# Two-layer sequence encoder with seven-product (Strassen–Winograd) feed-forward blocks

A Trainium2 kernel in Tile, and a series of changes to it. Each change is traced through the code, then its result is given.

The kernel normalises a 1,088-column activation, runs a gating and pooling mixer, a feed-forward block, a convolution mixer, a second feed-forward block and a final norm. Every matrix operand outside the norm sums is split into a high and a low part, and `mm3` adds three products per operand pair in PSUM. Each feed-forward block computes a 2×2 block product with seven products: `form` builds the weight sums, `forms_of_x` and the steps of `STEPS1` build the activation sums, `Hidden` reloads and splits the stored ones, and `products` accumulates them in PSUM pairs A, B and C. Weights queued by `plan` are prepared ahead by `ahead` into six `W` slots, and deferred work in `beside` is emitted between products. Tracked tile dependencies order the engines, and each tag's `bufs` count limits how many of its tiles are live.

## The inputs

The reference program's inputs, by name, type and shape:

~~~text
x_prompt: float32 [1, 1024, 1024]
x_sample: float32 [1, 64, 1024]
state_pool: float32 [1, 1, 15, 512]
state_conv_c: float32 [1, 1, 30, 512]
state_conv_d: float32 [1, 1, 2, 512]
norm_mix_g: float32 [2, 1024]
norm_ffn_g: float32 [2, 1024]
final_norm_g: float32 [1024]
w_in_even: float32 [1, 1024, 1536]
w_out_even: float32 [1, 1024, 1024]
a_w_s: float32 [1, 8, 128, 128]
a_b_s: float32 [1, 8, 128]
a_ln_g: float32 [1, 512]
a_ln_b: float32 [1, 512]
b_pool_w: float32 [1, 4, 128, 128]
b_scale: float32 [1, 512]
w_in_odd: float32 [1, 1024, 2560]
w_out_odd: float32 [1, 1024, 1024]
c_conv_w: float32 [1, 31, 512]
c_conv_b: float32 [1, 512]
c_ln_g: float32 [1, 512]
c_ln_b: float32 [1, 512]
d_conv_w: float32 [1, 3, 512]
w_ff1: float32 [2, 1024, 4096]
w_ff2: float32 [2, 4096, 1024]
~~~

## The kernel

This version passes the check below.

~~~python
from contextlib import ExitStack, nullcontext
import numpy as np
import concourse.bacc as bacc
import concourse.bass as bass
import concourse.tile as tile
from concourse import mybir
from concourse._compat import with_exitstack
from concourse.bass_utils import run_bass_kernel_spmd
F32 = mybir.dt.float32
F32R = mybir.dt.float32r
AF = mybir.ActivationFunctionType
ALU = mybir.AluOpType
P = 128
D = 1024
SEQ = 1024
DEC = 64
T = SEQ + DEC
KT = D // P
DFF = 4096
EPS = 1e-6
CH = [(0, 364), (364, 726), (726, 1088)]
NQ = 272
NH = 2 * NQ
C4 = [(NQ * i, NQ * i + NQ) for i in range(4)]
CW = 512
HB, HC, HD = 15, 30, 2
O_G = 0
O_BS = O_G + 5 * KT
O_CB = O_BS + 4
O_LG = O_CB + 4
O_LB = O_LG + 4
O_CW = O_LB + 4
O_DW = O_CW + 4 * 31
O_COR = O_DW + 4 * 3
NPAR = O_COR + 4 * 16
def segs(a, b, halo):
    out = []
    if a < SEQ:
        e = min(b, SEQ)
        out.append((0, halo + a, e - a))
    if b > SEQ:
        s = max(a, SEQ)
        out.append((s - a, 2 * halo + s, b - s))
    return out
@with_exitstack
def encoder(ctx, tc, ins, outs):
    nc = tc.nc
    act, dve, gp, pe, dma = nc.scalar, nc.vector, nc.gpsimd, nc.tensor, nc.sync
    pool = ctx.enter_context(tc.tile_pool(name="sb", bufs=1))
    uid = [0]
    stage, opened = {}, {}
    def open_side(side):
        close_side(side)
        uid[0] += 1
        es = ExitStack()
        p = es.enter_context(tc.tile_pool(name=f"{side}{uid[0]}", bufs=1, side=side, reuse_waits="tile"))
        opened[side] = es, p
    def close_side(side):
        if side in opened:
            opened.pop(side)[0].close()
    def open_psum(name, pairs):
        if stage:
            stage["exit"].close()
        es = stage["exit"] = ExitStack()
        stage["pairs"] = pairs
        stage["ps"] = es.enter_context(
            tc.tile_pool(name=f"ps{name}", bufs=1, space=bass.MemoryType.PSUM, reuse_waits="tile")
        )
    RIGHT = {"P1", "P2", "t", "raw", "FA", "vr", "sq", "RAW", "e", "cin", "dd", "wide", "yt"}
    LEFT = {"Q1", "Q2", "FB", "vl", "h", "cc"}
    def sb(shape, dt, tag, bufs):
        uid[0] += 1
        p = opened["right"][1] if tag in RIGHT else opened["left"][1] if tag in LEFT else pool
        return p.tile(shape, dt, tag=tag, bufs=bufs, name=f"{tag}_{uid[0]}")
    def p1():
        return sb([P, T], F32R, "P1", 8)
    def p2():
        return sb([P, T], F32R, "P2", 8)
    def q1(dt=F32R, n=T):
        return sb([P, n], dt, "Q1", 8)
    def q2(dt=F32R, n=T):
        return sb([P, n], dt, "Q2", 8)
    def tmp():
        return sb([P, 392], F32, "t", 7)
    def vr(n=NH):
        return sb([P, n], F32, "vr", 4)
    def vl(n=NH):
        return sb([P, n], F32, "vl", 4)
    turn = [0]
    def vs():
        turn[0] += 1
        return vl() if turn[0] % 2 else vr()
    def square_tile(n=NH):
        return sb([P, n], F32, "sq", 1)
    def raw_tile(n):
        if state["form"]:
            return sb([P, n], F32, "RAW", 2)
        return sb([P, n], F32, "raw", 2)
    def xs(n=T, dt=F32):
        return sb([P, n], dt, "X", 8)
    def psum():
        uid[0] += 1
        return stage["ps"].tile([P, 512], F32, tag="ps", bufs=5, name=f"ps_{uid[0]}")
    def psum3():
        uid[0] += 1
        return stage["ps"].tile([P, 1536], F32, tag="ps3", bufs=1, name=f"ps3_{uid[0]}")
    def pair():
        uid[0] += 1
        return stage["ps"].tile([P, 2, 512], F32, tag="pp", bufs=stage["pairs"], name=f"pp_{uid[0]}")
    epst = sb([P, 1], F32, "eps", 1)
    dve.memset(epst, EPS)
    warm = sb([P, 1], F32, "warm", 1)
    act.activation(warm, epst, AF.Copy)
    par = sb([P, NPAR], F32, "par", 1)
    ones = sb([P, P], F32, "ones", 1)
    dve.memset(ones, 1.0 / D)
    onec = sb([P, P], F32, "onec", 1)
    dve.memset(onec, 1.0 / CW)
    half = sb([P, 1], F32, "half", 1)
    dve.memset(half, -0.5)
    def col(o):
        return par[:, o : o + 1]
    def split(hi, lo, src):
        act.activation(hi, src, AF.Copy)
        dve.tensor_tensor(lo, src, hi.bitcast(F32), ALU.subtract)
    queue = []
    state = {"made": 0, "form": False}
    begun = set()
    made = {}
    SLOTS = 6
    def wslot(name, shape):
        uid[0] += 1
        return pool.tile(shape, F32R, tag="W", bufs=SLOTS, name=f"{name}_{uid[0]}")
    def plan(key, src, kind):
        queue.append((key, src, kind))
    def unit(src):
        raw = raw_tile(1024)
        wd = src.shape[1]
        dma.dma_start(out=raw[:, :wd], in_=src)
        if wd == 512:
            w = wslot("W", [P, 2, 512])
            hi, lo = w[:, 0], w[:, 1]
        else:
            hi, lo = wslot("Wh", [P, 1024]), wslot("Wl", [P, 1024])
        split(hi[:, :wd], lo[:, :wd], raw[:, :wd])
        return hi, lo
    four = {}
    def form(key, blocks):
        f = key[-1]
        n = blocks.shape[2]
        if f == 0:
            four["raw"], four["e"] = (sb([P, b, 512], F32, t, m)[:, :, :n] for b, t, m in ((4, "RAW", 2), (1, "e", 1)))
            dma.dma_start(out=four["raw"], in_=blocks)
        raw, e = four["raw"], four["e"]
        a11, a12, a22, a21 = (raw[:, i : i + 1] for i in range(4))
        into = {1: (e, a21, a22), 2: (e, e, a11), 4: (a11, a11, a21), 5: (e, e, a12)}.get(f)
        if into is not None:
            dve.tensor_tensor(*into, ALU.add)
        w = wslot("W", [P, 2, 512])
        split(w[:, 0:1, :n], w[:, 1:2, :n], (a11, e, e, a12, a11, e, a22)[f])
        return w
    def slots(src, kind):
        return 2 if kind == "w" and src.shape[1] == 1024 else 1
    def ahead(n):
        while state["made"] < len(queue):
            key, src, kind = queue[state["made"]]
            if kind == "stage":
                if key not in begun:
                    return
                state["made"] += 1
                continue
            if sum(s for s, _ in made.values()) + slots(src, kind) > n:
                return
            state["made"] += 1
            made[key] = (slots(src, kind), unit(src) if kind == "w" else form(key, src))
    def take(key, depth=4):
        while key not in made:
            n = len(made)
            ahead(sum(s for s, _ in made.values()) + 2)
            assert len(made) > n, key
        got = made.pop(key)[1]
        ahead(depth)
        return got
    def mm3(ps, pairs, first=True, last=True):
        n = len(pairs)
        for i, (lh, ll, rh, rl) in enumerate(pairs):
            s, e = first and i == 0, last and i == n - 1
            pe.matmul(ps, ll, rh, start=s, stop=False)
            pe.matmul(ps, lh, rl, start=False, stop=False)
            pe.matmul(ps, lh, rh, start=False, stop=e)
    def unit_pairs(w, h, c, ks, chunks=CH):
        a, b = chunks[c]
        return [
            (w[0][:, k * P : (k + 1) * P], w[1][:, k * P : (k + 1) * P], h[0][k][:, a:b], h[1][k][:, a:b])
            for k in ks
        ]
    def width(c):
        return CH[c][1] - CH[c][0]
    acc = sb([P, T], F32, "acc", 1)
    def add_square(at, x, first, eng=dve):
        n = x.shape[1]
        if first:
            act.activation(at, x, AF.Square)
        else:
            sq = tmp()
            act.activation(sq[:, :n], x, AF.Square)
            eng.tensor_tensor(at, at, sq[:, :n], ALU.add)
    def rsqrt_of(ps, n, r):
        a = tmp()
        act.activation(r, ps[:, :n], AF.Abs_reciprocal_sqrt, bias=epst)
        dve.scalar_tensor_tensor(out=a[:, :n], in0=ps[:, :n], scalar=EPS, in1=r, op0=ALU.add, op1=ALU.mult)
        dve.scalar_tensor_tensor(out=a[:, :n], in0=a[:, :n], scalar=-0.5, in1=r, op0=ALU.mult, op1=ALU.mult)
        dve.scalar_tensor_tensor(out=r, in0=a[:, :n], scalar=1.5, in1=r, op0=ALU.add, op1=ALU.mult)
        return r
    def rms(a, b):
        ps = psum()
        pe.matmul(ps[:, : b - a], ones, acc[:, a:b], start=True, stop=True)
        return rsqrt_of(ps, b - a, acc[:, a:b])
    def gain(h, k, x, gi, a, b):
        g = col(O_G + gi * KT + k)
        hi, lo = h[0][k][:, a:b], h[1][k][:, a:b]
        act.activation(hi, x, AF.Copy, scale=g)
        dve.scalar_tensor_tensor(out=lo, in0=x, scalar=g, in1=hi.bitcast(F32), op0=ALU.mult, op1=ALU.subtract)
    def rms_half(c, t):
        ps = pair()
        a = c * NH
        r = acc[:, a : a + NH].rearrange("p (h t) -> p h t", h=2)
        for i in range(2):
            pe.matmul(ps[:, i, :NQ], ones, r[:, i], start=True, stop=True)
        ps, t = ps[:, :, :NQ], halves(t)
        act.activation(r, ps, AF.Abs_reciprocal_sqrt, bias=epst)
        dve.scalar_tensor_tensor(out=t, in0=ps, scalar=EPS, in1=r, op0=ALU.add, op1=ALU.mult)
        dve.scalar_tensor_tensor(out=t, in0=t, scalar=-0.5, in1=r, op0=ALU.mult, op1=ALU.mult)
        dve.scalar_tensor_tensor(out=r, in0=t, scalar=1.5, in1=r, op0=ALU.add, op1=ALU.mult)
        return acc[:, a : a + NH]
    def halves(t):
        return t.rearrange("p (h t) -> p h t", h=2)
    for g in (3, 2, 1, 0):
        plan(("b", g), ins["wb"][g], "w")
    for m in range(4):
        plan(("u", m), ins["wu"][m], "w")
    MS = [m for k in range(4) for m in (k, k + 4)]
    for m in MS:
        plan(("o0", m), ins["wo0"][m], "w")
    for m in MS:
        plan(("o0b", m), ins["wo0"][m][:, 512:], "w")
    for m in MS:
        plan(("o0a", m), ins["wo0"][m][:, :512], "w")
    STEPS1 = [(0, (0,)), (1, (0,)), (0, (1,)), (1, (1,))] + [(i, (0, 1)) for i in range(2, 16)]
    STEPS2 = [(2, 0, 2, (2,)), (3, 0, 3, (3,)), (1, 0, 1, ()), (0, 0, 4, (4,))]
    STEPS2 += [((w - 4) % 4, w - 4, w, (w,)) for w in range(5, 16)]
    STEPS2 = [(*s, (0, 1)) for s in STEPS2]
    STEPS2 += [(j, 12 + j, 16, (), (c,)) for c in (1, 0) for j in range(4)]
    def plan_ff(layer):
        plan(f"f{layer}", None, "stage")
        for s, (i, _) in enumerate(STEPS1):
            src = ins[f"wf1_{layer}"][i].rearrange("p (b c) -> p b c", b=4)
            for f in range(7):
                plan(("f1", layer, s, f), src, "form")
        for s, (j, a, b, _, _) in enumerate(STEPS2):
            src = ins[f"wf2_{layer}"][j, :, :, a * P : b * P].rearrange("b p c -> p b c")
            for f in range(7):
                plan(("f2", layer, s, f), src, "form")
    plan_ff(0)
    plan("m1", None, "stage")
    for j in range(4):
        plan(("cg", j), ins["wi1"][4 + j], "w")
        plan(("ca", j), ins["wi1"][j], "w")
    for j in range(4):
        plan(("dc", j), ins["wi1"][12 + j], "w")
        plan(("dx", j), ins["wi1"][16 + j], "w")
        plan(("db", j), ins["wi1"][8 + j], "w")
    for m in MS:
        plan(("o1d", m), ins["wo1d"][m], "w")
    for c in range(2):
        for m in MS:
            plan(("o1c", c, m), ins["wo1c"][m], "w")
    plan_ff(1)
    open_psum("m0", 0)
    open_side("right")
    open_side("left")
    h = ([p1() for _ in range(KT)], [p2() for _ in range(KT)])
    def load_piece(a, b, tiles, per):
        x0 = []
        for k0 in range(0, KT, per):
            n = min(per, KT - k0)
            t = tiles()[:, : n * (b - a)].rearrange("p (k t) -> p k t", k=n)
            dma.dma_start(out=t, in_=ins["xT"][k0 : k0 + n, :, a:b].rearrange("k p t -> p k t"))
            x0.append(t)
        return x0
    def gains(x0, a, b):
        for k, xk in enumerate(t[:, k] for t in x0 for k in range(t.shape[1])):
            gain(h, k, xk, 0, a, b)
    def squares(x0, a, b, eng=gp):
        for t in x0:
            act.activation(t, t, AF.Square)
        s = [t[:, k] for t in x0 for k in range(t.shape[1])]
        eng.tensor_tensor(acc[:, a:b], s[0], s[1], ALU.add)
        for xk in s[2:]:
            eng.tensor_tensor(acc[:, a:b], acc[:, a:b], xk, ALU.add)
    PIECES = [(0, 128), (128, 256), (256, 384), (384, 736), (736, T)]
    dma.dma_start(out=par, in_=ins["par"])
    wv, wvr = [], []
    for i in range(4):
        wvr.append(xs(1024))
        dma.dma_start(out=wvr[i], in_=ins["wv"][i])
        if i == 0:
            x0 = [load_piece(*PIECES[0], lambda: xs(1024), KT)]
    x0.append(load_piece(*PIECES[1], lambda: xs(1024), KT))
    x0.append(load_piece(*PIECES[2], lambda: xs(1024), KT))
    lnab = xs(1024)
    dma.dma_start(out=lnab, in_=ins["lnab"])
    x0.append(load_piece(*PIECES[3], lambda: q1(F32), 3))
    for i in range(4):
        wv.append((q2(n=1024), q2(n=1024)))
        split(*wv[i], wvr[i])
        if i == 0:
            gains(x0[0], *PIECES[0])
    squares(x0[0], *PIECES[0])
    vt = []
    vps = [None] * 9
    def v_product(t):
        ps = vps[t] = psum()
        o = min(t * P, T - P)
        pick = lambda hk: hk[:, o : o + P]
        mm3(
            ps,
            [
                (
                    pick(h[0][k]),
                    pick(h[1][k]),
                    wv[k // 2][0][:, (k % 2) * 512 : (k % 2 + 1) * 512],
                    wv[k // 2][1][:, (k % 2) * 512 : (k % 2 + 1) * 512],
                )
                for k in range(KT)
            ],
        )
    vrt = [None] * 9
    def v_ms(t):
        o = min(t * P, T - P)
        ms = psum()
        pe.matmul(ms[:, :1], acc[:, o : o + P], ones[:, :1], start=True, stop=True)
        rt = vrt[t] = sb([P, 1], F32, "rt", 4)
        dve.tensor_scalar(out=rt, in0=ms[:, :1], scalar1=EPS, scalar2=1.0, op0=ALU.add, op1=ALU.mult)
        gp.tensor_tensor(rt, rt, half, ALU.pow)
    def v_norms(t):
        ps, rt = vps[t], vrt[t]
        g = sb([P, 512], F32, "raw", 2)
        act.activation(g, ps, AF.Gelu_apprx_tanh, scale=rt)
        st = sb([P, 6], F32, "st", 1)
        dve.bn_stats(st, g)
        mv = sb([P, 2], F32, "mv", 2)
        dve.bn_aggr(mv, st)
        rs = sb([P, 1], F32, "rs", 1)
        gp.tensor_scalar(out=rs, in0=mv[:, 1:2], scalar1=EPS, scalar2=1.0, op0=ALU.add, op1=ALU.mult)
        gp.tensor_tensor(rs, rs, half, ALU.pow)
        dve.scalar_tensor_tensor(
            out=g, in0=g, scalar=mv[:, 0:1], in1=lnab[:, :512], op0=ALU.subtract, op1=ALU.mult
        )
        dve.scalar_tensor_tensor(out=g, in0=g, scalar=rs, in1=lnab[:, 512:], op0=ALU.mult, op1=ALU.add)
        if t == 8:
            dma.dma_start(out=outs["v_s"], in_=g[P - DEC :, :])
        vv = q1(F32R, 1024)
        split(vv[:, :512], vv[:, 512:], g)
        vt.append(vv)
    def gating(blks):
        j = DEC if blks[0] == 8 else P
        p3 = psum3()
        for hp in range(4):
            ps = p3[:, 512 * hp : 512 * hp + 512] if hp < 3 else psum()
            p4 = ps.rearrange("p (b h i) -> p b h i", b=2, h=2)
            for bi, blk in enumerate(blks):
                vh = vt[blk][P - j :, hp * P : (hp + 1) * P]
                vl = vt[blk][P - j :, 512 + hp * P : 512 + (hp + 1) * P]
                wh, wl = (w[:, 2 * hp : 2 * hp + 2, :] for w in ((wsh3, wsl3) if j == P else wss3))
                mm3(p4[:, bi, :, :j], [(vh, vl, wh, wl)])
            nb = len(blks)
            o = blks[0] * P
            for q in range(2):
                r = slice(64 * q, 64 * q + 64)
                dve.tensor_tensor(
                    mix[hp][r, o : o + nb * j].rearrange("p (b i) -> p b i", b=nb),
                    p4[r, :nb, q, :j],
                    bsb[r, hp * P : hp * P + j].unsqueeze(1).to_broadcast([64, nb, j]),
                    ALU.add,
                )
    v_product(0)
    v_ms(0)
    gains(x0[1], *PIECES[1])
    squares(x0[1], *PIECES[1])
    v_product(1)
    gains(x0[2], *PIECES[2])
    v_ms(1)
    v_norms(0)
    squares(x0[2], *PIECES[2])
    v_product(2)
    gains(x0[3], *PIECES[3])
    v_ms(2)
    v_norms(1)
    v_product(3)
    squares(x0[3], *PIECES[3])
    bsb = xs(512)
    dma.dma_start(out=bsb, in_=ins["bsb"])
    wsh, wsl = xs(1024, F32R), xs(1024, F32R)
    wsr = sb([P, 8, P], F32, "raw", 2)
    dma.dma_start(out=wsr, in_=ins["wsT"])
    wsh3 = wsh.rearrange("p (h i) -> p h i", h=8)
    wsl3 = wsl.rearrange("p (h i) -> p h i", h=8)
    x0.append(load_piece(*PIECES[4], lambda: q1(F32), 3))
    v_norms(2)
    gains(x0[4], *PIECES[4])
    dve.memset(wsr[64:128, :, 0:64], 0.0)
    split(wsh3, wsl3, wsr)
    v_product(4)
    v_ms(3)
    v_ms(4)
    v_norms(3)
    squares(x0[4], *PIECES[4], dve)
    mix = [xs() for _ in range(4)]
    gating((0, 1))
    v_product(5)
    v_norms(4)
    wss = [wslot("Wh", [P, 1024]), wslot("Wl", [P, 1024])]
    wss3 = [w[P - DEC :, : 8 * DEC].rearrange("p (h i) -> p h i", h=8) for w in wss]
    wsr = sb([P, 8, DEC], F32, "raw", 2)
    dma.dma_start(out=wsr[P - DEC :], in_=ins["wsT"][:DEC, :, :DEC])
    split(wss3[0], wss3[1], wsr[P - DEC :])
    gating((2, 3))
    v_product(6)
    v_ms(5)
    v_norms(5)
    ahead(4)
    v_product(7)
    v_ms(6)
    v_norms(6)
    gating((4, 5))
    v_product(8)
    v_ms(7)
    v_norms(7)
    v_ms(8)
    v_norms(8)
    between = [lambda: gating((6, 7)), lambda: gating((8,))]
    pw = xs(1024, F32R)
    pwr = sb([P, 512], F32, "raw", 2)
    dma.dma_start(out=pwr, in_=ins["pw"])
    split(pw[:, :512], pw[:, 512:], pwr)
    NE = 2 * HB + T
    def pool_in(g):
        w = take(("b", g))
        z = q1(F32, NE)
        dve.memset(z[:, :HB], 0.0)
        dma.dma_start(out=z[:, HB + SEQ : 2 * HB + SEQ], in_=ins["spT"][g])
        for c, (a, b) in enumerate(CH):
            ps = psum()
            mm3(ps[:, : b - a], unit_pairs(w, h, c, range(KT)))
            if between and (g == 3 or c == 0):
                between.pop(0)()
            if g == 3:
                rms(a, b)
            for s, o, n in segs(a, b, HB):
                dve.tensor_tensor(z[:, o : o + n], ps[:, s : s + n], acc[:, a + s : a + s + n], ALU.mult)
        dma.dma_start(out=outs["pool_p"][g], in_=z[:, SEQ : SEQ + HB])
        dma.dma_start(out=outs["pool_s"][g], in_=z[:, NE - HB :])
        s, step = z, 1
        for i in range(g + 1):
            lo_ = 2 * step - 1
            nx = q1(F32, NE)
            dve.tensor_tensor(nx[:, lo_:], s[:, lo_:], s[:, lo_ - step : NE - step], ALU.add)
            s, step = nx, 2 * step
        dve.tensor_tensor(s[:, HB : HB + 16], s[:, HB : HB + 16], par[:, O_COR + 16 * g : O_COR + 16 * g + 16], ALU.mult)
        pl = q1(F32)
        for o, e, n in segs(0, T, HB):
            dve.scalar_tensor_tensor(
                out=pl[:, o : o + n], in0=s[:, e : e + n], scalar=1.0 / step, in1=z[:, e : e + n],
                op0=ALU.mult, op1=ALU.subtract,
            )
        ph, pl2 = q1(), q1()
        split(ph, pl2, pl)
        return ph, pl2
    yb = [None] * 4
    def pool_out(g, pp):
        yb[g] = (q2(), q2())
        for c, (a, b) in enumerate(CH):
            ps = psum()
            n = b - a
            wsl_ = slice(g * P, (g + 1) * P)
            mm3(ps[:, :n], [(pw[:, wsl_], pw[:, 512 + g * P : 512 + (g + 1) * P], pp[0][:, a:b], pp[1][:, a:b])])
            hi, lo = yb[g][0][:, a:b], yb[g][1][:, a:b]
            act.activation(hi, ps[:, :n], AF.Copy, scale=col(O_BS + g))
            dve.scalar_tensor_tensor(
                out=lo, in0=ps[:, :n], scalar=col(O_BS + g), in1=hi.bitcast(F32), op0=ALU.mult, op1=ALU.subtract
            )
    parts = [None] * 4
    for g in (3, 2, 1, 0):
        parts[g] = pool_in(g)
        if g < 3:
            between.append(lambda g=g: pool_out(g + 1, parts[g + 1]))
    between.append(lambda: pool_out(0, parts[0]))
    ya = []
    def u_tile(m):
        w = take(("u", m))
        ya.append((q1(), q1()))
        for c, (a, b) in enumerate(CH):
            ps = psum()
            n = b - a
            mm3(ps[:, :n], unit_pairs(w, h, c, range(KT)))
            if between and c == 0:
                between.pop(0)()
            u = tmp()
            dve.tensor_tensor(u[:, :n], ps[:, :n], acc[:, a:b], ALU.mult)
            act.activation(u[:, :n], u[:, :n], AF.Gelu_apprx_tanh)
            dve.tensor_tensor(mix[m][:, a:b], mix[m][:, a:b], u[:, :n], ALU.mult)
            split(ya[m][0][:, a:b], ya[m][1][:, a:b], mix[m][:, a:b])
    for m in range(4):
        u_tile(m)
    x = []
    def load_x(src):
        x.clear()
        for m in range(KT):
            xm = xs()
            dma.dma_start(out=xm, in_=src[m])
            x.append(xm)
    beside = []
    def aside(n=1):
        for _ in range(n):
            if beside:
                beside.pop(0)()
    PLACE = [0, 1, 2, 3, 5, 4, 6]
    FF = {}
    def open_first():
        open_side("right")
        state["form"] = True
        for k in range(4):
            FF[0, k] = sb([P, 7, 2, NQ], F32R, "FA", 4)
    def open_second():
        open_side("left")
        vl()
        for k in (3, 2, 0, 1):
            FF[1, k] = sb([P, 7, 2, NQ], F32R, "FB", 4)
    def less(o, p, q):
        dve.scalar_tensor_tensor(out=o, in0=p, scalar=-1.0, in1=q, op0=ALU.mult, op1=ALU.subtract)
    def forms_of_x(layer, k, c):
        a = c * NH
        g = lambda k: col(O_G + (2 * layer + 1) * KT + k)
        b = []
        def put(f, n, src):
            t = FF[c, k][:, f : f + n]
            split(t[:, :, 0], t[:, :, 1], src)
        def gains_():
            for i in range(2):
                b.append(halves(vr()))
                act.activation(b[i], halves(x[k + 4 * i][:, a : a + NH]), AF.Copy, scale=g(k + 4 * i))
            b.extend([halves(vr()), halves(vr())])
        def first():
            y1, y2, u, w = b
            dve.tensor_tensor(u[:, 0], y1[:, 0], y1[:, 1], ALU.subtract)
            dve.tensor_tensor(w[:, 0], y2[:, 1], y1[:, 1], ALU.subtract)
            put(0, 1, y1[:, 0:1])
        def second():
            y1, y2, u, w = b
            less(u[:, 1], u[:, 0], y2[:, 1])
            put(3, 2, y2)
        def third():
            y1, y2, u, w = b
            less(w[:, 1], u[:, 1], y2[:, 0])
            put(1, 2, u)
        return [gains_, first, second, third, lambda: put(5, 2, b[3])]
    def add_out(m, c, w, t, ks):
        a = c * NH
        ps = pair()
        for i in range(2):
            o = a + i * NQ
            mm3(
                ps[:, i, :NQ],
                [
                    (
                        w[0][:, q * P : (q + 1) * P],
                        w[1][:, q * P : (q + 1) * P],
                        t[0][k][:, o : o + NQ],
                        t[1][k][:, o : o + NQ],
                    )
                    for q, k in ks
                ],
            )
        xm = halves(x[m][:, a : a + NH])
        dve.tensor_tensor(xm, xm, ps[:, :, :NQ], ALU.add)
    def add_squares(m, c):
        a = c * NH
        at, xm = acc[:, a : a + NH], x[m][:, a : a + NH]
        if m == 0:
            act.activation(at, xm, AF.Square)
        else:
            sq = square_tile()
            act.activation(sq, xm, AF.Square)
            gp.tensor_tensor(at, at, sq, ALU.add)
    def last_parts(layer, c, weights, t, ks):
        later = []
        for m in MS:
            add_out(m, c, weights(m), t, ks)
            aside(2)
            add_squares(m, c)
            aside(1)
            if m >= 4:
                (beside if c == 0 else later).extend(forms_of_x(layer, m - 4, c))
        aside(len(beside))
        beside.extend(later)
    load_x(ins["xT"])
    open_psum("f0", 4)
    open_first()
    begun.add("f0")
    mixed = [t[0] for t in ya + yb], [t[1] for t in ya + yb]
    last_parts(0, 0, lambda m: take(("o0", m)), mixed, [(k, k) for k in (4, 5, 6, 7, 0, 1, 2, 3)])
    for i, m in enumerate(MS):
        add_out(m, 1, take(("o0b", m), 5), mixed, [(k - 4, k) for k in range(4, 8)])
        if i == 1:
            rms_half(0, vr())
    last_parts(0, 1, lambda m: take(("o0a", m), 5), mixed, [(k, k) for k in range(4)])
    drp = ctx.enter_context(tc.tile_pool(name="dr", bufs=1, space=bass.MemoryType.DRAM))
    xd = [drp.tile([P, T], F32, tag=f"xd{m}", name=f"xd{m}") for m in range(KT)]
    def feed_forward(layer, done):
        open_second()
        hd = [drp.tile([7, P, NH], F32, tag=f"hd{layer}_{i}", name=f"hd{layer}_{i}") for i in range(16)]
        def products(key, cs, n, rows):
            bank = {}
            for f, (name, first) in enumerate(
                (("A", True), ("B", True), ("A", False), ("C", True), ("A", False), ("B", False), ("A", False))
            ):
                if first:
                    bank[name] = pair()
                w = take((*key, f), 5)
                for c in cs:
                    ps = bank[name][:, c, :NQ]
                    for q in range(n):
                        lh, ll = w[:, 0, q * P : q * P + P], w[:, 1, q * P : q * P + P]
                        t = FF[c, rows[q]][:, PLACE[f]]
                        hi, lo = t[:, 0], t[:, 1]
                        s, e = first and q == 0, q == n - 1
                        pe.matmul(ps, ll, hi, start=s, stop=False, skip_group_check=True)
                        pe.matmul(ps, lh, lo, start=False, stop=False, skip_group_check=True)
                        pe.matmul(ps, lh, hi, start=False, stop=e, skip_group_check=True)
                yield f, bank[name][:, cs[0] : cs[-1] + 1, :NQ]
                aside(2)
        class Hidden:
            def __init__(self, i, buffer=vs):
                self.i, self.buffer = i, buffer
            def form(self, f):
                t = self.buffer()
                dma.dma_start(out=t, in_=hd[self.i][f])
                for c in range(2):
                    to = FF[c, self.i % 4][:, PLACE[f]]
                    split(to[:, 0], to[:, 1], t[:, c * NQ : c * NQ + NQ])
        factor = acc.rearrange("p (c h t) -> p c h t", c=2, h=2)
        for s, (i, cs) in enumerate(STEPS1):
            last = Hidden(0, vr) if s == len(STEPS1) - 1 else None
            if s == 2:
                aside(len(beside))
            z = {k: halves(vl() if last or s < 2 else vs()) for k in (0, 3, 1, 2)}
            for f, ps in products(("f1", layer, s), cs, 4, range(4)):
                v = {k: t[:, cs[0] : cs[-1] + 1] for k, t in z.items()}
                def keep(g, k):
                    dst = hd[i][g].rearrange("p (h t) -> p h t", h=2)[:, cs[0] : cs[-1] + 1]
                    dma.dma_start(out=dst, in_=v[k])
                def square(k, src):
                    r = factor[:, cs[0] : cs[-1] + 1, k % 2]
                    op = ALU.max if k < 2 else ALU.min
                    dve.scalar_tensor_tensor(out=v[k], in0=src, scalar=0.0, in1=r, op0=op, op1=ALU.mult)
                    act.activation(v[k], v[k], AF.Square)
                if f < 3:
                    act.activation(v[(0, 3, 1)[f]], ps, AF.Copy)
                elif f < 6:
                    k = (0, 3, 1)[f - 3]
                    dve.tensor_tensor(v[k], v[k], ps, ALU.add)
                    square(k, v[k])
                else:
                    square(2, ps)
                if f == 3:
                    keep(0, 0)
                if f == 4:
                    keep(5, 3)
                if f == 5:
                    dve.tensor_tensor(v[0], v[0], v[1], ALU.subtract)
                    keep(1, 0)
                    dve.tensor_tensor(v[1], v[3], v[1], ALU.subtract)
                    keep(4, 1)
                if f == 6:
                    keep(3, 2)
                    less(v[3], v[0], v[3])
                    keep(2, 3)
                    less(v[2], v[3], v[2])
                    keep(6, 2)
                if s == 1 and f == 1:
                    rms_half(1, square_tile())
                if last:
                    last.form(f)
        nxt = [Hidden(1)]
        for f in range(7):
            nxt[0].form(f)
        xv = [t.rearrange("p (c h t) -> p c h t", c=2, h=2) for t in x]
        started = set()
        for s, (j, lo, hi, make, cs) in enumerate(STEPS2):
            nxt = [Hidden(i) for i in make]
            for f, ps in products(("f2", layer, s), cs, hi - lo, [k % 4 for k in range(lo, hi)]):
                m, h = ((j, 0), (j + 4, 1), (j, 1), (j, 0), (j + 4, 1), (j, 1), (j + 4, 0))[f]
                t = xv[m][:, cs[0] : cs[-1] + 1, h]
                dve.tensor_tensor(t, t, ps, ALU.subtract if f in (1, 4, 6) else ALU.add)
                if hi == 16 and f >= 3:
                    (c,) = cs
                    t, at = xv[m][:, c, h], factor[:, c, h]
                    if (c, h) not in started:
                        started.add((c, h))
                        act.activation(at, t, AF.Square)
                    else:
                        sq = square_tile(NQ)
                        act.activation(sq, t, AF.Square)
                        gp.tensor_tensor(at, at, sq, ALU.add)
                for n in nxt:
                    n.form(f)
            if hi == 16 and j == 0:
                begun.add(f"m{layer + 1}")
            if hi == 16 and j == 3:
                done(cs[0])
    h1 = [None, None]
    def norm1(c):
        a = c * NH
        t = vr if c == 1 else lambda: sb([P, NH], F32, "yt", 3)
        def one(k):
            y, xk = t(), x[k][:, a : a + NH]
            dma.dma_start(out=xd[k][:, a : a + NH], in_=xk)
            dve.scalar_tensor_tensor(
                out=y, in0=xk, scalar=col(O_G + 2 * KT + k), in1=acc[:, a : a + NH], op0=ALU.mult, op1=ALU.mult
            )
            split(h1[c][0][k], h1[c][1][k], y)
        return [lambda: rms_half(c, t())] + [lambda k=k: one(k) for k in MS]
    def after(c):
        if c == 1:
            open_side("left")
            for i in (0, 1):
                h1[1 - i] = [[sb([P, NH], F32R, "h", 32) for _ in range(KT)] for _ in range(2)]
            beside.extend([lambda: None] * 2)
        beside.extend(norm1(c))
    feed_forward(0, after)
    h = h1
    RP, RD, NP2 = (2.85, 1.65), (2.4, 1.65), 18
    NC = 2 * HC + T
    ND = 2 * HD + T
    NO = HC + T
    open_side("right")
    state["form"] = False
    cin = [sb([P, NC], F32, "cin", 4) for _ in range(4)]
    cv = [t[:, :T] for t in cin]
    dd = [tuple(sb([P, T], F32R, "dd", 8) for _ in range(2)) for _ in range(4)]
    wide = lambda: sb([P, NH], F32, "wide", 5)
    open_psum("m1", 2)
    on_dve, on_pool = [], []
    credit = [0.0, 0.0]
    def last_on_act():
        return next(i for i in reversed(nc.cur_bb.bb.instructions) if i.engine == mybir.EngineType.Activation)
    def some(*rates):
        for i, q in enumerate((on_dve, on_pool)):
            credit[i] += rates[i]
            while credit[i] >= 1:
                credit[i] -= 1
                if q:
                    with tc.issue_after(last_on_act()) if q is on_pool else nullcontext():
                        q.pop(0)()
    def project(key, ps_of, rates, order=(1, 0), w=None):
        w = take(key) if w is None else w
        for c in order:
            ps = pair()
            for i in range(2):
                a = i * NQ
                mm3(
                    ps[:, i, :NQ],
                    [
                        (
                            w[0][:, k * P : (k + 1) * P],
                            w[1][:, k * P : (k + 1) * P],
                            h[c][0][k][:, a : a + NQ],
                            h[c][1][k][:, a : a + NQ],
                        )
                        for k in range(KT)
                    ],
                )
            ps_of(c, ps[:, :, :NQ])
            some(*rates)
        return w
    def pieces(c, t, ps, g, halo):
        g = halves(g)
        if c == 0:
            return [(halves(t[:, halo : halo + NH]), ps, g)]
        out = []
        for i in range(2):
            for s, o, n in segs(NH + i * NQ, NH + i * NQ + NQ, halo):
                out.append((t[:, o : o + n], ps[:, i, s : s + n], g[:, i, s : s + n]))
        return out
    def pair_of(j):
        sg = [None] * 2
        z = cin[j]
        def gate(c, ps):
            sg[c] = wide()
            act.activation(halves(sg[c]), ps, AF.Sigmoid)
        def glu(c, ps):
            for o, p, g in pieces(c, z, ps, sg[c], HC):
                dve.tensor_tensor(o, p, g, ALU.mult)
        def begin():
            dve.memset(z[:, :HC], 0.0)
            dma.dma_start(out=z[:, HC + SEQ : 2 * HC + SEQ], in_=ins["scT"][j])
        def end():
            dma.dma_start(out=outs["cc_p"][j], in_=z[:, SEQ : SEQ + HC])
            dma.dma_start(out=outs["cc_s"][j], in_=z[:, NC - HC :])
        return gate, glu, begin, end
    def conv_pairs():
        gate0, glu0, begin0, end0 = pair_of(0)
        gate1, glu1, begin1, end1 = pair_of(1)
        begin0()
        wg = project(("cg", 0), gate0, (0, 0), (1,))
        aside(3)
        wa = project(("ca", 0), glu0, (0, 0), (1,))
        aside(3)
        wg1 = project(("cg", 1), gate1, (0, 0), (1,))
        aside(len(beside))
        project(None, gate0, (0, 0), (0,), wg)
        project(None, glu0, (0, 0), (0,), wa)
        end0()
        conv(0)
        project(None, gate1, RP, (0,), wg1)
        begin1()
        project(("ca", 1), glu1, RP)
        end1()
        conv(1)
        later = []
        for j in (2, 3):
            gate, glu, begin, end = pair_of(j)
            begin()
            project(("cg", j), gate, RP)
            project(("ca", j), glu, RP)
            end()
            later = conv(j) or later
        return later
    def conv(j):
        z = cin[j]
        wk = lambda k: col(O_CW + 31 * j + k)
        cut = (31, 0, NP2, 0)[j]
        at = {}
        def first(k, o):
            act.activation(o, z[:, k : k + NO], AF.Identity, scale=wk(k), bias=col(O_CB + j) if k == 0 else 0.0)
        def on_gp(k):
            at["done"] = k + 1
            if k == 0:
                at["gp"] = xs(NO)
                return first(k, at["gp"])
            o, t = at["gp"], xs(NO)
            act.activation(t, z[:, k : k + NO], AF.Copy, scale=wk(k))
            if k < 30:
                return gp.tensor_tensor(o, o, t, ALU.add)
            for s, e, n in segs(0, T, HC):
                e -= HC
                gp.tensor_tensor(cv[j][:, s : s + n], o[:, e : e + n], t[:, e : e + n], ALU.add)
        def on_vec(k):
            if k == cut:
                at["ps"] = psum3()[:, :NO]
                return first(k, at["ps"])
            o = at["ps"]
            if k < 30:
                return dve.scalar_tensor_tensor(
                    out=o, in0=z[:, k : k + NO], scalar=wk(k), in1=o, op0=ALU.mult, op1=ALU.add
                )
            for s, e, n in segs(0, T, HC):
                e -= HC
                c = cv[j][:, s : s + n]
                dve.scalar_tensor_tensor(
                    out=c, in0=z[:, e + k : e + k + n], scalar=wk(k), in1=o[:, e : e + n], op0=ALU.mult, op1=ALU.add
                )
                if cut:
                    assert at["done"] == cut
                    dve.tensor_tensor(c, c, at["gp"][:, e : e + n], ALU.add)
        on_pool.extend([lambda k=k: on_gp(k) for k in range(cut)])
        rest = [lambda k=k: on_vec(k) for k in range(cut, 31)]
        if j == 2:
            return rest
        on_dve.extend(rest)
    def short_conv(j):
        gc = [None] * 2
        z, o = xs(ND), xs()
        dve.memset(z[:, :HD], 0.0)
        dma.dma_start(out=z[:, HD + SEQ : 2 * HD + SEQ], in_=ins["sdT"][j])
        def gate_c(c, ps):
            gc[c] = wide()
            act.activation(halves(gc[c]), ps, AF.Copy)
        def gate_x(c, ps):
            for o_, p, g in pieces(c, z, ps, gc[c], HD):
                dve.tensor_tensor(o_, p, g, ALU.mult)
        project(("dc", j), gate_c, RD)
        project(("dx", j), gate_x, RD)
        dma.dma_start(out=outs["cd_p"][j], in_=z[:, SEQ : SEQ + HD])
        dma.dma_start(out=outs["cd_s"][j], in_=z[:, ND - HD :])
        wk = lambda k: col(O_DW + 3 * j + k)
        for s, e, n in segs(0, T, HD):
            e -= HD
            act.activation(o[:, s : s + n], z[:, e : e + n], AF.Copy, scale=wk(0))
            for k in (1, 2):
                dve.scalar_tensor_tensor(
                    out=o[:, s : s + n], in0=z[:, e + k : e + k + n], scalar=wk(k), in1=o[:, s : s + n],
                    op0=ALU.mult, op1=ALU.add,
                )
        def gate_b(c, ps):
            a = c * NH
            oc = o[:, a : a + NH]
            dve.tensor_tensor(halves(oc), halves(oc), ps, ALU.mult)
            split(dd[j][0][:, a : a + NH], dd[j][1][:, a : a + NH], oc)
        project(("db", j), gate_b, RD)
    cc, means = [], {}
    def ln_steps(c):
        a, b = CH[c]
        n = b - a
        ct = [t[:, a:b] for t in cv]
        st = {}
        def plus(o, p, q):
            gp.tensor_tensor(o, p, q, ALU.add)
        def sums():
            s = st["s"] = tmp()[:, :n]
            t = tmp()[:, :n]
            plus(s, ct[0], ct[1])
            plus(t, ct[2], ct[3])
            plus(s, s, t)
        def centre():
            if not means:
                means["ps"] = psum3()
            mu = means["ps"][:, 512 * c : 512 * c + n]
            pe.matmul(mu, onec, st["s"], start=True, stop=True)
            s = None
            for j in range(4):
                dve.tensor_tensor(ct[j], ct[j], mu, ALU.subtract)
                q = tmp()[:, :n]
                act.activation(q, ct[j], AF.Square)
                if s is not None:
                    dve.tensor_tensor(q, s, q, ALU.add)
                s = q
            st["v"] = s
        def scale():
            var = means["ps"][:, 512 * c : 512 * c + n]
            pe.matmul(var, onec, st["v"], start=True, stop=True)
            r = st["r"] = tmp()[:, :n]
            rsqrt_of(var, n, r)
        def finish_(j):
            dve.tensor_tensor(ct[j], ct[j], st["r"], ALU.mult)
            act.activation(ct[j], ct[j], AF.Silu, scale=col(O_LG + j), bias=col(O_LB + j))
            split(cc[j][0][:, a:b], cc[j][1][:, a:b], ct[j])
        return sums, centre, scale, [lambda j=j: finish_(j) for j in range(4)]
    later = conv_pairs()
    on_dve.extend(later)
    s0, s1, s2 = [ln_steps(c) for c in range(3)]
    on_dve.extend([s0[0], s1[0], s2[0], s0[1], s1[1], s0[2], s2[1], s1[2], *s0[3], s2[2], *s1[3], *s2[3]])
    for j in range(4):
        short_conv(j)
    open_side("left")
    cc.extend(tuple(sb([P, T], F32R, "cc", 8) for _ in range(2)) for _ in range(4))
    load_x(xd)
    dh = [t[0] for t in dd], [t[1] for t in dd]
    for m in MS:
        w = take(("o1d", m))
        for c in range(2):
            add_out(m, c, w, dh, [(k, k) for k in range(4)])
            some(1.5, 0)
    while on_dve or on_pool:
        some(1, 1)
    open_psum("f1", 4)
    open_first()
    begun.add("f1")
    mixed = [t[0] for t in cc], [t[1] for t in cc]
    last_parts(1, 0, lambda m: take(("o1c", 0, m), 5), mixed, [(k, k) for k in range(4)])
    beside.extend([lambda: None] * 3 + [lambda: rms_half(0, vr())])
    last_parts(1, 1, lambda m: take(("o1c", 1, m), 5), mixed, [(k, k) for k in range(4)])
    def finish(c):
        a = c * NH
        t = vr if c == 1 else vs
        def scaled(k):
            xk = x[k][:, a : a + NH]
            act.activation(xk, xk, AF.Copy, scale=col(O_G + 4 * KT + k))
        def one(k):
            y = t()
            eng = gp if k in (4, 6) else dve
            eng.tensor_tensor(y, x[k][:, a : a + NH], acc[:, a : a + NH], ALU.mult)
            dma.dma_start(out=outs["yT"][k, :, a : a + NH], in_=y)
        return [lambda k=k: scaled(k) for k in MS] + [lambda: rms_half(c, t())] + [lambda k=k: one(k) for k in MS]
    feed_forward(1, lambda c: beside.extend(finish(c)))
    aside(len(beside))
    close_side("left")
    close_side("right")
    stage["exit"].close()
OUTS = {
    "yT": (KT, P, T),
    "v_s": (DEC, 512),
    "pool_p": (4, P, HB),
    "pool_s": (4, P, HB),
    "cc_p": (4, P, HC),
    "cc_s": (4, P, HC),
    "cd_p": (4, P, HD),
    "cd_s": (4, P, HD),
}
def lay_out(i):
    i = {k: np.asarray(v) for k, v in i.items()}
    c = np.ascontiguousarray
    out = {}
    xT = np.concatenate([i["x_prompt"][0], i["x_sample"][0]], axis=0).T
    out["xT"] = c(xT).reshape(KT, P, T)
    def by_m(w):
        k, m = w.shape
        return c(w.reshape(k // P, P, m // P, P).transpose(2, 1, 0, 3)).reshape(m // P, P, k)
    we = i["w_in_even"][0]
    out["wu"] = by_m(we[:, :512])
    out["wv"] = c(we[:, 512:1024].reshape(4, 2, P, 512).transpose(0, 2, 1, 3)).reshape(4, P, 1024)
    out["wb"] = by_m(we[:, 1024:])
    out["wo0"] = by_m(i["w_out_even"][0])
    out["wi1"] = by_m(i["w_in_odd"][0])
    wo1 = i["w_out_odd"][0]
    out["wo1c"] = by_m(wo1[:512])
    out["wo1d"] = by_m(wo1[512:])
    for l in range(2):
        w1 = i["w_ff1"][l].reshape(2, 4, P, 16, 2, P).transpose(3, 2, 4, 0, 1, 5).reshape(16, P, 4, 512)
        out[f"wf1_{l}"] = c(w1[:, :, [0, 1, 3, 2]]).reshape(16, P, 2 * D)
        w2 = i["w_ff2"][l].reshape(16, 2, P, 2, 4, P).transpose(4, 3, 1, 2, 0, 5).reshape(4, 4, P, 16 * P)
        out[f"wf2_{l}"] = c(w2[:, [0, 1, 3, 2]])
    out["wsT"] = c(i["a_w_s"][0].transpose(2, 0, 1))
    out["pw"] = c(i["b_pool_w"][0].transpose(1, 0, 2)).reshape(P, 512)
    bs = i["a_b_s"][0].reshape(4, 2, 1, P)
    out["bsb"] = c(np.broadcast_to(bs, (4, 2, 64, P)).transpose(1, 2, 0, 3)).reshape(P, 512)
    ln = np.concatenate([i["a_ln_g"][0], i["a_ln_b"][0]])
    out["lnab"] = c(np.broadcast_to(ln[None], (P, 1024)))
    out["spT"] = c(i["state_pool"][0, 0].T).reshape(4, P, HB)
    out["scT"] = c(i["state_conv_c"][0, 0].T).reshape(4, P, HC)
    out["sdT"] = c(i["state_conv_d"][0, 0].T).reshape(4, P, HD)
    def cols(v):
        return v.reshape(-1, P).T
    cor = np.zeros((4, 16), np.float32)
    for g in range(4):
        w = 2 ** (g + 1)
        cor[g] = w / np.minimum(w, np.arange(16) + 1)
    out["par"] = c(
        np.concatenate(
            [
                cols(i["norm_mix_g"][0]), cols(i["norm_ffn_g"][0]),
                cols(i["norm_mix_g"][1]), cols(i["norm_ffn_g"][1]), cols(i["final_norm_g"]),
                cols(i["b_scale"][0]), cols(i["c_conv_b"][0]), cols(i["c_ln_g"][0]), cols(i["c_ln_b"][0]),
                c(i["c_conv_w"][0].reshape(31, 4, P).transpose(2, 1, 0)).reshape(P, 124),
                c(i["d_conv_w"][0].reshape(3, 4, P).transpose(2, 1, 0)).reshape(P, 12),
                np.broadcast_to(cor.reshape(1, 64), (P, 64)).astype(np.float32),
            ],
            axis=1,
        )
    )
    return out
def kernel(**inputs):
    arrays = lay_out(inputs)
    nc = bacc.Bacc("TRN2", target_bir_lowering=False, num_devices=1, dynamic_dma_scratch_size=1024)
    ins = {
        n: nc.dram_tensor(f"in_{n}", a.shape, mybir.dt.from_np(a.dtype), kind="ExternalInput").ap()
        for n, a in arrays.items()
    }
    outs = {n: nc.dram_tensor(f"out_{n}", s, F32, kind="ExternalOutput").ap() for n, s in OUTS.items()}
    with tile.TileContext(nc) as tc:
        encoder(tc, ins, outs)
    r = run_bass_kernel_spmd(nc, [{f"in_{n}": a for n, a in arrays.items()}], core_ids=[0]).results[0]
    got = {n: np.asarray(r[f"out_{n}"]) for n in OUTS}
    def rows(n):
        a = got[n]
        return np.ascontiguousarray(a.reshape(512, a.shape[2]).T)[None, None]
    y = got["yT"].reshape(D, T)
    return (
        np.ascontiguousarray(y[:, :SEQ].T)[None],
        np.ascontiguousarray(y[:, SEQ:].T)[None],
        rows("pool_p"),
        rows("cc_p"),
        rows("cd_p"),
        got["v_s"][None, None],
        rows("pool_s"),
        rows("cc_s"),
        rows("cd_s"),
    )
~~~

## The check

Each version is built for the chip and then run in the instruction-level simulator with its race detector on. The run must end, and the outputs must be finite and agree with the reference within bounds. A version can fail by a data race (a PSUM bank conflict among them), a semaphore race, a deadlock, NaN or inf, wrong values, a read of memory that it has not written, or a refusal by the build. The simulator fills memory that was never written with NaN and refuses most reads of bytes that still belong to an earlier tile. Tile gives a tile its slot at its first write; tiles of one tag take their slots in the order in which the code first writes them, while other ready work may be reordered; a deadlock over slots is found when the kernel is built.

## Change 1, to the kernel above

~~~diff
--- before.py
+++ after.py
@@ -91,7 +91,7 @@
         turn[0] += 1
         return vl() if turn[0] % 2 else vr()
     def square_tile(n=NH):
-        return sb([P, n], F32, "sq", 1)
+        return sb([P, n], F32, "sq", 2)
     def raw_tile(n):
         if state["form"]:
             return sb([P, n], F32, "RAW", 2)
@@ -149,15 +149,15 @@
         f = key[-1]
         n = blocks.shape[2]
         if f == 0:
-            four["raw"], four["e"] = (sb([P, b, 512], F32, t, m)[:, :, :n] for b, t, m in ((4, "RAW", 2), (1, "e", 1)))
-            dma.dma_start(out=four["raw"], in_=blocks)
+            four["raw"], four["e"] = (sb([P, b, 512], F32, t, 2)[:, :, :n] for b, t in ((3, "RAW"), (1, "e")))
+            dma.dma_start(out=four["raw"], in_=blocks[:, 0:3])
+            dma.dma_start(out=four["e"], in_=blocks[:, 3:4])
         raw, e = four["raw"], four["e"]
-        a11, a12, a22, a21 = (raw[:, i : i + 1] for i in range(4))
-        into = {1: (e, a21, a22), 2: (e, e, a11), 4: (a11, a11, a21), 5: (e, e, a12)}.get(f)
+        into, b = {1: (e, 2), 2: (e, 0), 4: (raw[:, 0:1], 3), 5: (e, 1)}.get(f, (None, None))
         if into is not None:
-            dve.tensor_tensor(*into, ALU.add)
+            gp.dma_start(out=into, in_=blocks[:, b : b + 1], accum_op=ALU.add)
         w = wslot("W", [P, 2, 512])
-        split(w[:, 0:1, :n], w[:, 1:2, :n], (a11, e, e, a12, a11, e, a22)[f])
+        split(w[:, 0:1, :n], w[:, 1:2, :n], (raw[:, 0:1], e, e, raw[:, 1:2], raw[:, 0:1], e, raw[:, 2:3])[f])
         return w
     def slots(src, kind):
         return 2 if kind == "w" and src.shape[1] == 1024 else 1
@@ -689,7 +689,7 @@
                     less(v[2], v[3], v[2])
                     keep(6, 2)
                 if s == 1 and f == 1:
-                    rms_half(1, square_tile())
+                    rms_half(1, vs())
                 if last:
                     last.form(f)
         nxt = [Hidden(1)]
~~~

The change gives `sq` two buffers, cuts `RAW` to three blocks with `e` loaded separately, forms the weight sums with accumulating Pool DMAs, and passes `rms_half(1, ...)` a `vs()` tile. Two things are to be checked: whether each `split` in `form` reads `e` or `raw[:, 0:1]` holding exactly its intended sum, and whether the `vs()` tile gets a slot without waiting on work that waits for it.

`lay_out` orders the blocks `[0, 1, 3, 2]`, so blocks 0 to 3 are a11, a12, a22 and a21. `raw` holds the first three and `e` starts as a21. The DMAs add block 2 to `e` at `f` 1, block 0 at 2 and block 1 at 5, and block 3 to `raw[:, 0:1]` at 4, after `f` 0 read plain a11. Each rewrites bytes that an earlier load, DMA or `split` touched, so it waits for them and the next `split` waits for it. The Trainium skill's page "DMA: Bandwidth & Descriptors" ties accumulation to GpSimd, which issues these. Every sum is the intended one.

This `vs()` is call 1 in layer 0 and, after 1 + 60 + 105 calls, call 167 in layer 1: odd, so `vl`. Step 0's four `vl` tiles are released by step 0's own stores and half 0 of `factor`, independent of `rms_half(1, ...)`. Step 1's `z` 0 and 3 take two slots, this tile a third, and its last reader is inside `rms_half`.

The right pool's 90,368 bytes, `sb`'s 67,168 and the left's 70,656 make 228,192 of 228,352, the 229,376 active bytes less the 1,024 of `dynamic_dma_scratch_size`.

Verdict: it passes the check.

Result: the version passed the check.

## Change 2, on top of change 1

~~~diff
--- before.py
+++ after.py
@@ -689,7 +689,7 @@
                     less(v[2], v[3], v[2])
                     keep(6, 2)
                 if s == 1 and f == 1:
-                    rms_half(1, vs())
+                    rms_half(1, square_tile())
                 if last:
                     last.form(f)
         nxt = [Hidden(1)]
~~~

The change passes `rms_half(1, ...)` at `s == 1 and f == 1` a tile from `square_tile()` instead of `vs()`, with `sq` at two buffers. Two things are to be checked: whether the `sq` tile gets a slot once earlier `add_squares` tiles are released, and whether the `vl` and `vr` tiles still get slots without a cycle now that `vs()` alternates one call differently.

`last_parts` for half 1 writes seven `sq` tiles, since `m == 0` squares straight into `acc`. Each is written by a Square and read by one `gp.tensor_tensor(at, at, sq, ALU.add)`. The matmuls of `rms_half(1, ...)` read `acc[:, NH:]`, so they follow all seven adds. The new tile is first written by a `scalar_tensor_tensor` that reads their PSUM result, by which point every earlier `sq` tile has had its last read. Both slots are open to it, and its own last reader is the last `scalar_tensor_tensor` of `rms_half`.

Steps 0 and 1 call `vl()` four times each. Step 0's tiles end with its own stores and half 0 of `factor`, which frees the four slots for step 1. The first `vs()` call is now `z[0]` at `s == 2`, so steps 2 to 16 take two `vl` and two `vr` each. In layer 1 the first of them is call 166 and gives `vr`, with the same two-and-two count. `aside(len(beside))` stands before that `z`, so the `vr` tiles of `forms_of_x` are written first and end within `forms_of_x`, at a `split` into `FF` or a `less`. No tile waits on a later one.

Verdict: it passes the check.

Result: the version passed the check.

## Change 3, on top of change 2

~~~diff
--- before.py
+++ after.py
@@ -91,7 +91,7 @@
         turn[0] += 1
         return vl() if turn[0] % 2 else vr()
     def square_tile(n=NH):
-        return sb([P, n], F32, "sq", 2)
+        return sb([P, n], F32, "sq", 1)
     def raw_tile(n):
         if state["form"]:
             return sb([P, n], F32, "RAW", 2)
~~~

The change reduces the `sq` tag from two buffers to one, leaving the accumulating DMAs in `form` as they are. Two things are to be checked: whether each `square_tile()` can wait for the previous one's last reader without a cycle through Pool's adds and DMAs, and whether `rms_half(1, square_tile())` gets its single slot while `products` still holds PSUM pairs.

Apart from the one passed to `rms_half(1, ...)`, each `sq` tile has one writer, a Square on the Scalar engine, and one reader, Pool's add into `acc`. That add needs only its own `sq` tile and the `acc` left by the Square or add before it, so the next Square waits for work that is already fed. The accumulating DMAs write `e` and `raw[:, 0:1]`, and share no bytes with `sq` or `acc`. They wait for loads and for `split`, whose `W` slots are freed by matmuls. Those matmuls, in `add_out` and `products`, read activation forms, mixer tiles and weights, never `sq`. No path leads from an add back to a later Square.

`rms_half(1, ...)` first writes its tile after its matmuls read `acc[:, NH:]`, hence after the seventh add, so the one slot is free. Its PSUM pair is the third of step 1, after A and B. Four pairs exist, and step 0's A, B and C end when its `f` 6, 5 and 3 results are read into `vl` tiles. With those gone A and B hold two, leaving one for `rms_half` and one for C.

Verdict: it passes the check.

Result: the version passed the check.

## Change 4, to the kernel above

~~~diff
--- before.py
+++ after.py
@@ -91,7 +91,7 @@
         turn[0] += 1
         return vl() if turn[0] % 2 else vr()
     def square_tile(n=NH):
-        return sb([P, n], F32, "sq", 1)
+        return sb([P, n], F32, "sq", 2)
     def raw_tile(n):
         if state["form"]:
             return sb([P, n], F32, "RAW", 2)
~~~

The change raises the `sq` tag from one buffer to two, with every use of `square_tile` left as printed. Two things are to be checked: whether the right-side pool with the second `sq` buffer fits in SBUF beside `FA`, `RAW`, `e`, `vr`, the left side and `sb`, and whether each `sq` slot is reused only after Pool's add or `rms_half` has finished with it.

`open_first` opens the right pool while the first left pool is still open, because `last_parts` reads `ya` and `yb` from it and `open_second` comes only in `feed_forward`. The right pool's slots are `FA` 4 × 7 × 2 × 272 × 4 = 60,928 bytes, `RAW` 2 × 8,192 = 16,384, `e` 2,048, `vr` 4 × 2,176 = 8,704 and `sq` 2 × 2,176 = 4,352. Together they are 92,416 bytes, 90.25 KiB per partition.

The left pool holds `Q1` 8 × 4,480, as `NE` is 1,118 words rounded to 32 bytes, and `Q2` 8 × 4,352: 70,656. The `sb` pool holds `X` 35,840, `W` 24,576, `acc` 4,352, `par` 1,024, `ones` and `onec` 1,024, and 352 in small tags: 67,168. The Trainium skill's page "SBUF — State Buffer" gives 229,376 active bytes per partition. That leaves 91,552 even before the 1,024 of `dynamic_dma_scratch_size`, short of 92,416.

Reuse of the two slots is ordered, since a third `sq` tile waits for the first one's Pool add or `rms_half` read. The right pool has no room, so the build cannot place it.

Verdict: the build refuses it.

Result: the version was refused by the build.

~~~text
ValueError: Not enough space for pool "right277" with 90.25 kb per partition, max_allocated=0 in MemoryType.SB. There was 88.25 kb per partition left
  Pool allocated at kernel.py:56
  line 1062, in kernel: encoder(tc, ins, outs)
~~~

## Change 5, to the kernel above

~~~diff
--- before.py
+++ after.py
@@ -553,12 +553,12 @@
             b.extend([halves(vr()), halves(vr())])
         def first():
             y1, y2, u, w = b
-            dve.tensor_tensor(u[:, 0], y1[:, 0], y1[:, 1], ALU.subtract)
-            dve.tensor_tensor(w[:, 0], y2[:, 1], y1[:, 1], ALU.subtract)
+            gp.tensor_tensor(u[:, 0], y1[:, 1], y1[:, 0], ALU.subtract)
+            gp.tensor_tensor(w[:, 0], y2[:, 1], y1[:, 1], ALU.subtract)
             put(0, 1, y1[:, 0:1])
         def second():
             y1, y2, u, w = b
-            less(u[:, 1], u[:, 0], y2[:, 1])
+            gp.tensor_tensor(u[:, 1], y2[:, 1], u[:, 0], ALU.subtract)
             put(3, 2, y2)
         def third():
             y1, y2, u, w = b
~~~

The change moves three subtractions in `forms_of_x` from the Vector engine to Pool, and writes those for `u[:, 0]` and `u[:, 1]` with different operands. Two things are to be checked: whether `u` and the `w[:, 1]` derived from it in `third` hold the signed values that `products` expects, and whether Pool's writes to `u` and `w` are complete before `less` and `put` read them.

Write y10 and y11 for the two time halves of `y1`, and y20 and y21 for those of `y2`. `less(o, p, q)` gives −p − q. The kernel above has `u[:, 0]` = y10 − y11 and `u[:, 1]` = y11 − y10 − y21. The new lines give y11 − y10 and y21 − y11 + y10, both negated, while `w[:, 0]` stays y21 − y11. `third` is untouched, so `w[:, 1]` = −`u[:, 1]` − y20 changes from y10 − y11 + y21 − y20 to y11 − y10 − y21 − y20, which is no negation.

`products` adds with fixed signs. At `f` 4, `v[3]` is (a21+a22)·`u[:, 0]` + a11·y10 + (a11+a21+a22)·`u[:, 1]` + (a11+a21)·`w[:, 0]`. The a11 terms used to cancel, leaving −(a21·y11 + a22·y21). Now they sum to 2·a11·(y10 − y11 + y21).

Pool's writes are tracked, so `less` and `put` wait for them. The values themselves are wrong. `pool_p`, `pool_s` and `v_s` precede `feed_forward` and stay right; `yT`, `cc_p`, `cc_s`, `cd_p` and `cd_s` follow it and come out wrong.

Verdict: it gives wrong values.

Result: the version gave wrong values.

~~~text
output 0 (1, 1024, 1024): relative error 1.230e+00 (under 2e-2 is asked for); farthest at (0, 115, 869): -4.034398555755615 for 2.851954460144043
output 1 (1, 64, 1024): relative error 1.229e+00 (under 2e-2 is asked for); farthest at (0, 34, 69): 3.4176979064941406 for -2.0721547603607178
output 2 (1, 1, 15, 512): relative error 4.284e-07 (under 2e-2 is asked for); farthest at (0, 0, 5, 37): -1.709538221359253 for -1.709540605545044
output 3 (1, 1, 30, 512): relative error 1.220e+00 (under 2e-2 is asked for); farthest at (0, 0, 21, 402): 3.214825391769409 for -0.2939143180847168
output 4 (1, 1, 2, 512): relative error 1.387e+00 (under 2e-2 is asked for); farthest at (0, 0, 0, 30): -3.4447944164276123 for 3.9897170066833496
[cut]
~~~

## Change 6, to the kernel above

~~~diff
--- before.py
+++ after.py
@@ -347,11 +347,11 @@
         ps, rt = vps[t], vrt[t]
         g = sb([P, 512], F32, "raw", 2)
         act.activation(g, ps, AF.Gelu_apprx_tanh, scale=rt)
-        st = sb([P, 6], F32, "st", 1)
+        st = sb([P, 6], F32, "st", 2)
         dve.bn_stats(st, g)
         mv = sb([P, 2], F32, "mv", 2)
         dve.bn_aggr(mv, st)
-        rs = sb([P, 1], F32, "rs", 1)
+        rs = sb([P, 1], F32, "rs", 2)
         gp.tensor_scalar(out=rs, in0=mv[:, 1:2], scalar1=EPS, scalar2=1.0, op0=ALU.add, op1=ALU.mult)
         gp.tensor_tensor(rs, rs, half, ALU.pow)
         dve.scalar_tensor_tensor(
~~~

The change raises the `st` and `rs` tags in `v_norms` from one buffer to two. Two things are to be checked: whether the `sb` pool with the two extra small buffers fits in SBUF beside the left and right pools in every stage, and whether each call's `bn_aggr` and final `scalar_tensor_tensor` read the `st` and `rs` written for that same call.

`st` is 24 bytes and `rs` 4 per partition, and each slot is rounded up to 32, so the second buffers add 64 bytes to `sb`: 67,168 becomes 67,232. The tightest stage is `open_first` with the `Q1` and `Q2` pool still open: left 70,656 and right 60,928 + 16,384 + 2,048 + 8,704 + 2,176 = 90,240. The three total 228,128. The Trainium skill's page "SBUF — State Buffer" gives 229,376 active bytes, and the 1,024 of scratch leaves 228,352, so the pools fit.

Each `v_norms` call makes its own `st`, `mv` and `rs` tiles, and the later lines name those same tiles. `bn_aggr` reads the `st` that this call's `bn_stats` wrote, and the tracked dependency orders the two. `rs` is written by Pool's `tensor_scalar` and `pow`, then read as `scalar=rs` by the last `scalar_tensor_tensor`, which waits for Pool. A slot returns to the tag after that tile's last reader, so call t + 2 cannot overwrite what call t still reads. Those readers need only `g`, `mv` and `lnab`, so no slot waits on a later call.

Verdict: it passes the check.

Result: the version passed the check.
